# A change to a kernel

A Trainium2 kernel in Tile. Each change is traced through the code before it is run; then its result is given, and at the end why.

## The inputs

From the reference program:

~~~python
D_MODEL = 1024
BATCH = 1
SEQ = 256
DEPTH = 2
CHUNK = 64
Q_BLOCK = 128
P_DIM = 256
MLA_HEADS = 8
MLA_NOPE = 64
MLA_ROPE = 32
MLA_V = 64
Q_LORA = 256
KV_LORA = 256
ROPE_BASE = 10000.0
SB_HEADS = 8
SB_DIM = 64
FOX_HEADS = 16
FOX_DIM = 64
D_FF = ((-(-8 * D_MODEL // 3)) + 255) // 256 * 256
DEEPNORM_ALPHA = (2.0 * DEPTH) ** 0.25
DEEPNORM_BETA = (8.0 * DEPTH) ** -0.25
N_EVEN = (DEPTH + 1) // 2
N_ODD = DEPTH // 2
IN_A = Q_LORA + KV_LORA + MLA_ROPE
IN_B = 3 * SB_HEADS * SB_DIM
IN_C = 3 * FOX_HEADS * FOX_DIM + FOX_HEADS
MIX_A = MLA_HEADS * MLA_V + SB_HEADS * SB_DIM
MIX_C = FOX_HEADS * FOX_DIM
DEPTH_2 = 1
D_MIX = D_MODEL
RET_HEADS = 4
RET_DK = 128
RET_DV = 128
RET_CHUNK = 128
NSA_HEADS = 8
NSA_KV_GROUPS = 2
NSA_HPG = NSA_HEADS // NSA_KV_GROUPS
NSA_DH = 64
CMP_LEN = 32
CMP_STRIDE = 16
CMP_HID = 256
SEL_BLOCK = 64
SEL_TOPN = 16
WINDOW = 512
FORCED_SCORE = 1e9
ROPE_THETA = 10000.0
PEER_HEADS = 8
PEER_NKEYS = 128
PEER_TOPK = 16
PEER_DQ = 256
def setup_inputs(seed=0):
    out = dict(first_inputs(seed))
    for name, value in second_inputs(seed + 1).items():
        if name != "x":
            out[name + "_2"] = value
    return out
def setup_inputs(seed=0):
    import zlib
    import numpy as np
    out = dict(_drawn_inputs(seed))
    spreads = {}
    factors = {'a_q_norm': 8.0,
     'a_kv_norm': 8.0,
     'ple_b_gate': 8.0,
     'b_ada_2': 3.448,
     'g_norm_mix_2': 8.0,
     'pe_cmp_k_2': 8.0,
     'pe_cmp_v_2': 8.0,
     'w_cmp_k1_2': 3.569,
     'b_cmp_k1_2': 8.0,
     'w_cmp_k2_2': 3.546,
     'b_cmp_v1_2': 40.966,
     'g_norm_ffn_2': 7.647,
     'g_norm_final_2': 7.789}
    for name, (base, spread) in spreads.items():
        noise = np.random.default_rng([zlib.crc32(name.encode()), seed]).standard_normal(out[name].shape)
        drawn = base * np.exp(spread * noise) if base else spread * noise
        out[name] = __import__('jax').numpy.asarray(drawn.astype(out[name].dtype))
    for name, factor in factors.items():
        out[name] = (out[name] * factor).astype(out[name].dtype)
    return out
~~~

## The kernel

This version passes the check below. Parts that the changes do not touch are left out, as marked.

~~~python
import math
from contextlib import ExitStack
import numpy as np
import concourse.bass as bass
import concourse.tile as tile
from concourse import mybir
from concourse.ap import dram_disjoint_views
F32 = mybir.dt.float32
F32R = mybir.dt.float32r
BF = mybir.dt.bfloat16
U32 = mybir.dt.uint32
I32 = mybir.dt.int32
AF = mybir.ActivationFunctionType
ALU = mybir.AluOpType
AX = mybir.AxisListType
PSUM = bass.MemoryType.PSUM
DRAM = bass.MemoryType.DRAM
NEG = -1e30
# ... lines 19 to 25 stand in the diff
DFF = 2816
NF = DFF // 128
W2C = [4, 4, 4, 4, 4, 2]
A_GROUPS = [352, 352, 352]
C_GROUPS = [400, 384, 256]
M_GROUPS = [384, 408, 512, 512, 512, 512, 512]
VEC = {}
_n = 0
for _k, _w in (("ln1g0", 8), ("ln1b0", 8), ("ln2g0", 8), ("ln2b0", 8), ("ln1g1", 8), ("ln1b1", 8),
               ("ln2g1", 8), ("ln2b1", 8), ("qn", 2), ("kvn", 2), ("gmix", 8), ("gffn", 8),
               ("bada", 48), ("c", 8), ("pek", 16), ("pev", 16)):
    VEC[_k] = (_n, _w)
    _n += _w
NVEC = _n
ROWS = ["ln1g0", "ln1b0", "ln2g0", "ln2b0", "pleb0", "ln1g1", "ln1b1", "ln2g1", "ln2b1", "pleb1",
        "bga1", "bga2", "gfin", "misc"]
CON = {}
CON_W = {}
for _c, _items in (("conP", (("ident", 128), ("ones", 128), ("iota", 128))),
                   ("con0", (("chunk", 128), ("pastT", 128), ("past01", 128), ("negtri", 128), ("mlatab", 256),
                             ("mlac", 64), ("mlas", 64))),
                   ("con1", (("causal", 128), ("cumu", 256), ("foxab", 4))),
                   ("conM", (("causal2", 128), ("retc", 256), ("rets", 256), ("nsac", 128), ("nsas", 128),
                             ("dmat", 1024), ("cmask", 32), ("csel", 8), ("cblk", 512), ("fold", 32)))):
    _n = 0
    for _k, _w in _items:
        CON[_k] = (_c, _n, _w)
        _n += _w
    CON_W[_c] = _n
def constants():
    f = np.float32
    out = {c: np.zeros((128, n), f) for c, n in CON_W.items()}
    def put(k, a):
        c, o, w = CON[k]
        a = np.asarray(a, f)
        out[c][:a.shape[0], o:o + w] = a.reshape(a.shape[0], w)
    i = np.arange(128)
    put("ident", np.eye(128))
    put("ones", np.ones((128, 128)))
    for k in ("causal", "causal2"):
        put(k, np.where(i[None, :] <= i[:, None], 0.0, NEG))
    put("chunk", np.where(i[None, :] // 64 <= i[:, None] // 64, 0.0, NEG))
    past = i[:, None] < i[None, :]
    put("pastT", np.where(past, 0.0, NEG))
    put("past01", past)
    put("negtri", -(i[:, None] >= i[None, :]).astype(f))
    put("cumu", np.arange(128)[:, None] <= np.arange(256)[None, :])
    def rope(dim):
        inv = (1.0 / (f(10000.0) ** (np.arange(0, dim, 2, dtype=f) / f(dim)))).astype(f)
        ang = (np.arange(256, dtype=f)[:, None] * inv[None, :]).astype(f)
        return np.cos(ang), np.sin(ang)
    def tok(a):
        return a.reshape(2, 128, -1).transpose(1, 0, 2)
    c, s = rope(32)
    put("mlac", tok(np.concatenate([c, c], 1)))
    put("mlas", tok(np.concatenate([-s, s], 1)))
    put("mlatab", np.concatenate([np.ones((64, 256)), c.T, c.T, -s.T, s.T], 0))
    c, s = rope(128)
    put("retc", tok(np.concatenate([c, c], 1)))
    put("rets", tok(np.concatenate([-s, s], 1)))
    c, s = rope(64)
    put("nsac", tok(np.concatenate([c, c], 1)))
    put("nsas", tok(np.concatenate([-s, s], 1)))
    dm = np.zeros((128, 4, 256))
    d = np.arange(256)[None, :] - np.arange(128)[:, None]
    for h in range(4):
        lg = np.log1p(-(2.0 ** (-5.0 - h)))
        dm[:, h] = np.where(d >= 0, np.exp(np.where(d >= 0, d, 0) * lg), 0.0) * 128.0 ** -0.5
    put("dmat", dm)
    put("iota", np.broadcast_to(i, (128, 128)))
    ab = np.zeros((32, 4))
    ab[0::2] = [0.0, 1.0, -8.0, 0.0]
    ab[1::2] = [8.0, 0.0, 0.0, 1.0]
    put("foxab", ab)
    t = np.arange(256).reshape(2, 128).T
    n = np.arange(16)
    cm = np.where((16 * n + 31 <= t[:, :, None]) & (n < 15), 0.0, NEG)
    put("cmask", cm)
    put("fold", i[:, None] % 32 == np.arange(32)[None, :])
    put("csel", i[:, None] // 16 == np.arange(8)[None, :])
# ... lines 106 to 124 left out
def prep(z):
# ... lines 126 to 157 left out
    for l in range(2):
# ... lines 159 to 162 left out
        for h in range(2):
            k = 0
            for i, n in enumerate(W2C):
# ... lines 166 to 178 left out
    for i, a in enumerate([np.concatenate([kc, ks, kw], 1), np.concatenate([vc, vs, vw, gt.reshape(D, 24)], 1), nq, rq, rk, rv, rg]):
# ... lines 180 to 191 left out
    o["up"] = np.ascontiguousarray(z["peer_up_2"][0])
# ... lines 193 to 199 left out
        for nm in ("ln1", "ln2"):
# ... lines 201 to 213 left out
        for nm in ("ln1", "ln2"):
# ... lines 215 to 227 left out
def build(tc, nc, I, out, dbg=None):
    P = 128
    es = ExitStack()
    cp = es.enter_context(tc.tile_pool(name="cp", bufs=1))
    wp = es.enter_context(tc.tile_pool(name="wp", bufs=1))
    xp = es.enter_context(tc.tile_pool(name="xp", bufs=2))
# ... lines 234 to 237 left out
    def nm(s):
        cnt[0] += 1
        return f"{s}_{cnt[0]}"
    def acc():
        return ps.tile([P, 512], F32, tag="acc", name=nm("acc"))
    def mt():
        return ps.tile([P, 512], F32, tag="mt", name=nm("mt"))
# ... lines 245 to 259 left out
    ga = cp.tile([P, 2, D], F32, name="ga")
# ... lines 261 to 265 left out
    def load(src, n, part, lo_eng=None, before=None, behind=None):
# ... lines 267 to 274 left out
        for o in range(0, n, part):
            hi = wp.tile([P, 1024], F32R, tag="wh", name=nm("wh"), bufs=4)
            lo = wp.tile([P, 1024], F32R, tag="wl", name=nm("wl"), bufs=4)
            eng = dve if lo_eng is None else lo_eng[(o // part) % len(lo_eng)]
            i = act.copy(hi[:, :part], r[:, o:o + part])
            j = eng.tensor_sub(lo[:, :part], r[:, o:o + part], hi[:, :part].bitcast(F32))
# ... lines 281 to 290 left out
    class Ordered:
        def __init__(self, eng, on):
            self.eng, self.on, self.last = eng, on, None
        def __getattr__(self, name):
            f = getattr(self.eng, name)
            def issue(*args, **kw):
                inst = f(*args, **kw)
                if self.on:
                    after(inst, self.last)
                self.last = inst
# ... lines 301 to 312 left out
    def mm3(o, lh, ll, rh, rl, first, last):
        mm(o, lh, rh, start=first, stop=False)
        mm(o, lh, rl, start=False, stop=False)
        mm(o, ll, rh, start=False, stop=last)
# ... lines 317 to 320 left out
        if dbg is not None and key in dbg:
# ... lines 322 to 330 left out
    def csl(half):
        return slice(half * 512, (half + 1) * 512)
# ... lines 333 to 337 left out
    def token_major(T, srcs, widths_kc, n, cb, K=8, hook=None, tail=0, before=None, lo_eng=None, behind=None,
                    between=None):
        banks = [acc(), acc()]
        last = []
        k = 0
        for src, kc in zip(srcs, widths_kc):
            for h, l in load(src, kc * n, 2 * n, lo_eng, None if k else before, behind):
                for kk in range(2):
# ... lines 346 to 348 left out
                    if k >= K - tail:
                        last.append((k, h[:, s], l[:, s]))
# ... lines 351 to 354 left out
        for tt in range(2):
            if tt and between:
                between()
            for k, h, l in last:
# ... lines 359 to 375 left out
        after(act.activation(r, var, AF.Sqrt, bias=eps, scale=scale), prev)
        dve.reciprocal(r, r)
        return r
    def transposed(src, g=None, b=None, between=None):
        T = T_tiles(range(4))
        ms = [mt().rearrange("p (k t) -> p k t", k=2) for _ in range(4)]
        for tt in range(2):
# ... lines 383 to 387 left out
        if g is None:
            for j in range(4):
                T["last"] = put_hl(*T[j], ms[j])
            return T
        for j0 in (0, 2):
# ... lines 393 to 404 left out
            for j, t in zip((j0, j0 + 1), ts):
                if j:
                    T["last"] = put_hl(*T[j], t)
        return T
    def halves_T(src, g=None, b=None):
        T = T_tiles(range(4))
        ms = []
        def half(tt):
            if not ms:
                ms.extend(mt().rearrange("p (k t) -> p k t", k=2) for _ in range(4))
# ... lines 415 to 417 left out
            for j in range(4):
# ... lines 419 to 430 left out
                T["last", tt] = T["last"] = put_hl(h, l, t)
# ... lines 432 to 435 left out
    def layer_norm(r, grow, brow, between=None):
        parts = (slice(0, 384), slice(384, 768))
        rest = slice(768, D)
        for tt in range(2):
            st = sp.tile([P, 2, 6], F32, tag="st", name=nm("st"), bufs=2)
            mv = sp.tile([P, 3], F32, tag="mv", name=nm("mv"))
            for hh in range(2):
                dve.bn_stats(st[:, hh], r[:, tt, csl(hh)])
# ... lines 444 to 458 left out
        for half in range(2):
# ... lines 460 to 463 left out
    def new_x():
        return xp.tile([P, 2, D], F32, tag="x", name=nm("x"))
    def residual(x, r):
        def cb(tt, half, b):
            dve.scalar_tensor_tensor(r[:, tt, csl(half)], x[:, tt, csl(half)], ROOT2, b, op0=ALU.mult, op1=ALU.add)
        return cb
    def logits(q, k, mask, rows=128):
        banks = [mt(), mt()]
# ... lines 472 to 487 left out
    def transposeP(pt):
        outs = []
        for j in range(2):
            m = mt()
# ... lines 492 to 527 left out
    def act_set(i, prev=None):
        prev = prev or act.last
# ... lines 530 to 559 left out
    def ada_sum(g, a):
        br = row("bga1" if g == 2 else "bga2") if g in (2, 5) else None
        for hh in range(2):
            m = acc()
            if br is not None:
                mm(m, C("ones"), a[:, csl(hh)], start=True, stop=True)
                ada["adds"].append((ga[:, g // 3, csl(hh)], m, br[:, csl(hh)]))
# ... lines 567 to 573 left out
    def square_sum(x, tt, half):
        sq = sp.tile([P, 512], BF, tag="sqd", name=nm("sqd"), bufs=1)
        act.activation(sq, x[:, tt, csl(half)], AF.Square, accum_out=sqs[:, tt, half:half + 1])
    def rms_rows(x, xn, tt):
# ... lines 578 to 580 left out
        rooted = act.last
        i = dve.tensor_scalar(xn[:, tt, csl(0)], x[:, tt, csl(0)], rs, None, op0=ALU.mult)
        act.activation(xn[:, tt, csl(1)], x[:, tt, csl(1)], AF.Copy, scale=rs)
# ... lines 584 to 592 left out
    def ple_proj(half):
        (h, lo), (wh, wl) = ple["x"], ple["w"]
        for tt in range(2):
            b = acc()
            for k in range(2):
                mm3(b, h[:, k, tsl(tt)], lo[:, k, tsl(tt)], wh[:, csl(k)], wl[:, csl(k)], k == 0, k == 1)
            after(act.copy(ple["out"][:, tt, csl(half)], b), normed[0])
    def ffn_ple(x, l, ada_ids, gb):
        with tc.tile_pool(name=f"ff{l}", bufs=1) as fp:
# ... lines 602 to 605 left out
            ada["gate"] = T["last"]
# ... lines 607 to 619 left out
            r = new_x()
# ... lines 621 to 636 left out
            r2 = new_x()
            mark = ple["mark"] = {}
            def cbp(tt, half, b):
                t = fp.tile([P, 512], F32, tag="plet", name=nm("plet"), bufs=2)
                mark["b", tt] = dve.tensor_add(t, b, br[:, csl(half)])
# ... lines 642 to 644 left out
                dve.tensor_mul(t, t, pr[:, tt, csl(half)])
                mark["x", tt] = dve.tensor_add(r2[:, tt, csl(half)], t, r[:, tt, csl(half)])
# ... lines 647 to 652 left out
            halves(T, f"pg_{l}", cbp, between=lambda: half_T(1),
                   behind=[(None, normed[2])] * 2 + [(None, T["last", 0])] * 2)
# ... lines 655 to 662 left out
    x = new_x()
    identb = cp.tile([P, P], BF, name="identb")
    sc = cp.tile([P, 8], F32, name="sc")
    def load_x_T(j):
        s = csl(j)
# ... lines 668 to 676 left out
    with tc.tile_pool(name="a0", bufs=1) as hp:
# ... lines 678 to 689 left out
        with tc.tile_pool(name="a0p", bufs=1) as pp0:
# ... lines 691 to 717 left out
            def small_T(xn, g, tag):
                m = mt().rearrange("p (k t) -> p k t", k=2)
# ... lines 720 to 742 left out
            mkr = mt()
# ... lines 744 to 767 left out
        with tc.tile_pool(name="a0a", bufs=2) as ap:
# ... lines 769 to 783 left out
            def sb_z(m, j, a, last):
                q, k = QK[j][a * 64:(a + 1) * 64, 0], QK[j][a * 64:(a + 1) * 64, 1]
                mm(m[:, 0:256], k[:, 0:128], q, start=True, stop=last)
                mm(m[:, 256:384], k[:, 128:256], q[:, 128:256], start=last, stop=last)
            def sb_soft(j):
                SBS[j] = []
                ms = [mt(), mt()]
# ... lines 791 to 803 left out
            def sb_att(j):
                ATT[j] = []
                for a in range(2):
                    s = SBS[j][a]
                    m2 = mt()
# ... lines 809 to 835 left out
            r = new_x()
# ... lines 837 to 844 left out
    with tc.tile_pool(name="a1", bufs=1) as hp:
# ... lines 846 to 868 left out
        def rest_T():
            ada_sum(*ada["late"].pop(0))
            half_T(1)
            ada_adds(T["last"])
# ... lines 873 to 875 left out
        m = mt()[:32]
# ... lines 877 to 913 left out
        r = new_x()
# ... lines 915 to 926 left out
    def make(eng, first=None):
# ... lines 928 to 935 left out
        after(eng.tensor_sub(lo, r, hi.bitcast(F32)), first)
# ... lines 937 to 940 left out
    with tc.tile_pool(name="a2", bufs=1) as hp:
# ... lines 942 to 949 left out
        def rope_tm(b, nh, d, cc, s_):
            A = hp.tile([P, 512], F32, tag="ropeA", name=nm("rA"), bufs=2)[:, :nh * d].rearrange("p (h d) -> p h d", h=nh)
# ... lines 952 to 954 left out
            dve.tensor_mul(A, bv, cc[:, None, :].to_broadcast([P, nh, d]))
            dve.tensor_mul(Bt[:, :, :hd], bv[:, :, hd:], s_[:, None, :hd].to_broadcast([P, nh, hd]))
            dve.tensor_mul(Bt[:, :, hd:], bv[:, :, :hd], s_[:, None, hd:].to_broadcast([P, nh, hd]))
            return A, Bt
# ... lines 959 to 966 left out
        def cbm0(tt, b):
            A, Bt = rope_tm(b, 6, 64, ctab("nsac", tt), ctab("nsas", tt))
            for d in range(2):
                pool_.tensor_add(kvc[:, 0, tt, :, d], A[:, 0:2], Bt[:, 0:2])
            pool_.tensor_add(ksw[:, tt].rearrange("p a (g d) -> p (a g) d", g=2), A[:, 2:6], Bt[:, 2:6])
# ... lines 972 to 976 left out
        def cbm2(tt, b):
            A, Bt = rope_tm(b, 8, 64, ctab("nsac", tt), ctab("nsas", tt))
            pool_.tensor_add(nqr[:, tt].rearrange("p (h d) -> p h d", h=8), A, Bt)
        def cbm3(tt, b):
            act.activation(sg[:, tt], b, AF.Silu)
        def cbrope(dst):
            def f(tt, b):
                A, Bt = rope_tm(b, 4, 128, ctab("retc", tt), ctab("rets", tt))
                pool_.tensor_add(dst[:, tt].rearrange("p (h d) -> p h d", h=4), A, Bt)
# ... lines 986 to 988 left out
        def tr4(dst, srcs):
            m = mt()
            for i, s in enumerate(srcs):
# ... lines 992 to 1000 left out
        def blocks(n):
            c2 = hp.tile([P, 2, 256], F32, tag="c2", name=nm("c2"))
            m = mt().rearrange("p (g t) -> p g t", g=2)
# ... lines 1004 to 1023 left out
        def hidden_sum(n):
            four = hp.tile([P, 256], F32, tag="hid4", name=nm("hid4"))
            act.copy(four, HID[n])
            b = mt()[:32, :256]
# ... lines 1028 to 1033 left out
        def compressed_T(n):
            hid = HID[n]
            hidT = hp.tile([P, 2, 128], F32, tag="hidT", name=nm("hidT"))
            m = mt()
# ... lines 1038 to 1043 left out
        def compressed(n):
# ... lines 1045 to 1047 left out
            m = mt()
# ... lines 1049 to 1063 left out
        def cmp_logits(tt):
            m = mt()[:, :128]
# ... lines 1066 to 1083 left out
        def cmp_T():
            m = mt()
# ... lines 1086 to 1104 left out
        py = []
# ... lines 1106 to 1111 left out
        def ret_scores(h_):
            m = mt()
# ... lines 1114 to 1141 left out
        def ret_out(y):
            oT.update(T_tiles((2, 3)))
            for j2 in range(2):
                m = mt()
# ... lines 1146 to 1173 left out
            return f
        def first():
            compressed(1)
            PT = transposeP(PS.pop(0))
            cmp_logits(0)
            cmp_logits(1)
            nsa_logits(1)
            nsa_pv(0, PT)
        group8(T, "m_g3", 512, cbrope(rqk[0]), hook={1: lambda: (compressed(0), compressed_T(1)), 2: first, 6: step(1, cmp_T)})
        group8(T, "m_g4", 512, cbrope(rqk[1]), hook={2: step(2), 4: lambda: ret_T(0), 6: step(3)})
        group8(T, "m_g5", 512, cbv, hook={2: step(4), 4: lambda: ret_T(1), 6: step(5)})
        def scores(*hs):
            return lambda: [ret_scores(h) for h in hs]
        group8(T, "m_g6", 512, cbm3, hook={2: scores(0, 1), 4: step(6), 6: scores(2, 3)})
        py += [acc(), acc()]
        for h_ in range(4):
            ret_pv(h_)
        y = ret_norm()
        step(7)()
        xm = new_x()
        act_set(3)
        def cbo(tt, half, b):
            t = hp.tile([P, 512], F32, tag="ropeA", name=nm("mo"), bufs=2)
            mark["b", tt] = dve.tensor_mul(t, b, ga[:, 0, csl(half)])
            mark["x", tt] = dve.tensor_add(xm[:, tt, csl(half)], t, x[:, tt, csl(half)])
            square_sum(xm, tt, half)
            if half:
                mark["n", tt], _ = rms_rows(xm, x, tt)
        halves(oT, "m_out", cbo, hook={4: lambda: ret_out(y)})
    dump("x4", xm)
    for first in (mark["x", 0], mark["n", 0]):
        make(dve, first)
    T = transposed(x, am[:, 1], modT[:, 2], between=lambda: ada_sum(5, last_ada[0]))
    ada_adds(T["last"])
    x = xm
    pp = es.enter_context(tc.tile_pool(name="pp", bufs=1))
    NE, NA = 64, 24
    cnt_b = []
    store = {}
    nxt = [0]
    spare = []
    def block(n=512):
        return pp.tile([P, 516], F32, tag="A", name=nm("A"), bufs=NA)[:, :n]
    def quarters(A):
        return A.rearrange("p (q w) -> p q w", q=4)[:, :, 0:128]
    def keep(e, home=None):
        if NA0 <= e < NB0:
            store[e] = home if home is not None else block(516)
            return quarters(store[e])
        store[e] = home[:, 0:512] if home is not None else spare.pop(0) if spare else block()
        return store[e].rearrange("p (q w) -> p q w", q=4)
    def feed(eng, lag):
        while order and freed and freed[0] <= now[0] - lag:
            freed.pop(0)
            make(eng)
    def down_steps():
        A, b = keep(TURN[nxt[0]]), acc()
        nxt[0] += 1
        for a in range(2):
            h, l = made.pop(0)
            for k in range(8):
                xh, xl = T[k // 2]
                mm3(b[:, a * 256:(a + 1) * 256], h[:, tsl(k)], l[:, tsl(k)], xh[:, k % 2], xl[:, k % 2], k == 0, k == 7)
                if k == 7:
                    freed.append(now[0])
                    if a:
                        act.activation(A, b.rearrange("p (q w) -> p q w", q=4), AF.Gelu_apprx_tanh)
                yield
    run = [None, 0]
    def fill(n, eng, lag):
        now[0] += 1
        feed(eng, lag)
        for _ in range(n):
            if run[1] == 0:
                if nxt[0] == NST:
                    return
                run[:] = [down_steps(), 16]
            next(run[0])
            run[1] -= 1
    def more_down(w=None):
# ... lines 1254 to 1260 stand in the diff
    with tc.tile_pool(name="rp", bufs=1) as rp:
        sk = [block() for _ in range(4)]
        for i, s in enumerate(sk):
            nc.sync.dma_start(s, I["sk"][:, csl(i)])
        idx = rp.tile([P, 2, 16, 8, 4], BF, name="idxf")
        vals = block().rearrange("p (a h s k) -> p a h s k", a=2, h=8, s=2)
        tv = rp.tile([P, 8, 16], F32, name="tv")
        tj = rp.tile([P, 8, 16], U32, name="tj")
        iu = block().bitcast(U32).rearrange("p (a h s k) -> p a h s k", a=2, h=8, s=2)
        slotw = rp.tile([P, P], F32, name="slotw")
        slotb = rp.tile([P, 2, P, 4], BF, name="slotb")
        slotp = rp.tile([P, P, 3, 4], BF, name="slotp")
        iota1 = rp.tile([P, P], BF, name="iota1")
        iota4 = rp.tile([P, 16, 4], BF, name="iota4")
        oh2 = xp.tile([P, 2, 16, 128], BF, tag="x", name="oh2")
        cand = xp.tile([P, 8, 112], F32, tag="row", name="cand", bufs=2)
        L2 = xp.tile([P, 2, 8, P], BF, tag="row", name="L2", bufs=2)
        def top16(rows):
            for v, vout, iout in rows:
                dve.max(vout[:, 0:8], v)
            for v, vout, iout in rows:
                dve.max_index(iout[:, 0:8], vout[:, 0:8], v)
            for v, vout, iout in rows:
                dve.match_replace(v, vout[:, 0:8], v, -3e38)
            for v, vout, iout in rows:
                dve.max(vout[:, 8:16], v)
            for v, vout, iout in rows:
                dve.max_index(iout[:, 8:16], vout[:, 8:16], v)
        def query(c, w):
            q = block()
            act.copy(q, feat_pair(T, w=w, by_k=c == 0))
            return q.rearrange("p (a t) -> p a t", a=2)
        def scores(c, q):
            m = mt()
            for tt in range(2):
                for p_ in range(2):
                    mm(m[:, tsl(tt * 2 + p_)], q[:, p_, tsl(tt)], sk[c // 2][:, tsl(2 * (c % 2) + p_)], start=True, stop=True)
            S = block()
            act.copy(S, m)
            return S.rearrange("p (a b n) -> p a b n", a=2, b=2)
        def key_rows(c, S):
            return [(S[:, tt, p_], vals[:, tt, c, p_], iu[:, tt, c, p_]) for tt in range(2) for p_ in range(2)]
        def pair_rows(tt, c, n=1):
            v, o = vals[:, tt, c:c + n], cand[:, c:c + n]
            dve.tensor_add(o[:, :, 0:64].rearrange("p h (a b) -> p h a b", a=4),
                           v[:, :, 0, 0:4, None].to_broadcast([P, n, 4, 16]),
                           v[:, :, 1, None, :].to_broadcast([P, n, 4, 16]))
            dve.tensor_add(o[:, :, 64:112].rearrange("p h (a b) -> p h a b", a=12),
                           v[:, :, 0, 4:16, None].to_broadcast([P, n, 12, 4]),
                           v[:, :, 1, None, 0:4].to_broadcast([P, n, 12, 4]))
            return [(cand[:, i], tv[:, i], tj[:, i]) for i in range(c, c + n)]
        def slots(tt):
            for p_ in range(2):
                act.copy(idx[:, p_], iu[:, tt, :, p_].rearrange("p h r -> p r h")[:, :, :, None].to_broadcast([P, 16, 8, 4]))
            ev = block()[:, 0:384].rearrange("p (a h k) -> p a h k", a=3, h=8)
            w = ev[:, 2]
            fill(8, dve, 1)
            dve.tensor_sub(w, tv, tv[:, :, 0:1].to_broadcast([P, 8, 16]))
            act.activation(w, w, AF.Exp)
            ab_ = block().bitcast(U32).rearrange("p (a n) -> p a n", a=4)
            abf = rp.tile([P, 5, 128], BF, tag="abf", name=nm("abf"))
            j = tj.rearrange("p h k -> p (h k)")
            for i, (n, op) in enumerate(((4, ALU.logical_shift_right), (2, ALU.logical_shift_right),
                                         (15, ALU.bitwise_and), (3, ALU.bitwise_and))):
                dve.tensor_scalar(ab_[:, i], j, n, None, op0=op)
            dve.tensor_copy(abf[:, 0:4], ab_)
            far = abf[:, 4]
            dve.tensor_scalar(far, abf[:, 0], 4.0, None, op0=ALU.is_ge)
            dve.tensor_scalar(abf[:, 1], abf[:, 1], -12.0, None, op0=ALU.add)
            dve.tensor_sub(abf[:, 1::2], abf[:, 1::2], abf[:, 0:4:2])
            dve.tensor_mul(abf[:, 1::2], abf[:, 1::2], far[:, None, :].to_broadcast([P, 2, 128]))
            dve.tensor_add(abf[:, 0:4:2], abf[:, 0:4:2], abf[:, 1::2])
            fill(6, dve, 1)
            ohs = []
            for p_ in range(2):
                oh = oh2[:, p_]
                dve.tensor_tensor(oh.rearrange("p r (a b) -> p r a b", b=4),
                                  abf[:, 2 * p_].rearrange("p (a b) -> p a b", b=4)[:, None].to_broadcast([P, 16, 32, 4]),
                                  iota4[:, :, None, :].to_broadcast([P, 16, 32, 4]), op=ALU.is_equal)
                oh4 = oh.rearrange("p r (h k d) -> p (r h) k d", h=8, d=4)
# ... lines 1341 to 1351 left out
            for p_, oh in enumerate(ohs):
                dve.tensor_add(ev[:, p_].rearrange("p h k -> p (h k)"), oh[:, 0], oh[:, 1])
            return ev
        def slots_T(tt, ev):
            m = mt()
# ... lines 1357 to 1366 left out
        def gen_chunk(ch):
            stg = rp.tile([P, P, 16], F32, tag="stg", name=nm("stg"), bufs=2)
            for q8 in range(2):
# ... lines 1370 to 1376 left out
                for q4 in range(2):
# ... lines 1378 to 1382 left out
                    m = mt()
                    for i in range(4):
# ... lines 1385 to 1387 left out
                        mm(cnt_b[0][:, ch // 8 * NJ:(ch // 8 + 1) * NJ], R[:, 4 * q4 + i], L[:, 4 * q4 + i, 2 * NA0:2 * NB0],
# ... lines 1389 to 1393 left out
        for _ in range(2):
            make(dve, T["last"])
# ... lines 1396 to 1412 left out
        for tt in range(2):
# ... lines 1414 to 1434 left out
    dve.on = False
    mp_ = es.enter_context(tc.tile_pool(name="mp", bufs=2))
    W = 257
    Pd = nc.dram_tensor("Pd", (NJ * P, W), F32, kind="Internal").ap()
    Pv = dram_disjoint_views(Pd, NJ)
    wk = xp.tile([P, 1024], F32, tag="row", name="wk", bufs=2)
    Mf, uf = wk[:, 0:2 * NJ].bitcast(BF), wk[:, 784:784 + NJ].bitcast(BF)
    M = Mf.rearrange("p (c j) -> p c j", c=4)
    totf = wk[:NJ, 224:480].bitcast(BF)
    totb = totf.rearrange("p (c t) -> p c t", c=4)
    pr = wk[:, 224:224 + 4 * NJ]
    posi = wk[:, 672:672 + NJ].bitcast(U32)
    u2 = uf.rearrange("p (b j) -> p b j", b=2)
    few = wk[:, 784:792]
# ... lines 1449 to 1451 left out
    pool_.iota(pid[:, 0:1].bitcast(I32), pattern=[[0, 1]], base=0, channel_multiplier=1)
    act.copy(oneb, C("ones"))
    dve.tensor_copy(pid[:, 1:2], pid[:, 0:1].bitcast(I32))
    dve.tensor_scalar(tri, C("iota"), pid[:, 1:2], None, op0=ALU.is_gt)
    dve.tensor_scalar(uf, cnt_b[0][:, 0:2 * NJ], 0.5, None, op0=ALU.is_gt)
    dve.tensor_mul(M[:, 1], u2[:, 0], u2[:, 1])
    dve.tensor_sub(M[:, 0:3:2], u2, M[:, 1, None, :].to_broadcast([P, 2, NJ]))
    dve.tensor_sub(M[:, 3], oneb[:, :NJ], u2[:, 0])
    dve.tensor_sub(M[:, 3], M[:, 3], M[:, 2])
    b = mt()
    for c in range(4):
        mm(b[:NJ, tsl(c)], M[:, c], oneb, start=c == 0, stop=c == 3)
    act.copy(totf, b[:NJ])
# ... lines 1465 to 1468 left out
    def load_gates():
        if groups:
            g = groups.pop(0)
            gates[g] = mp_.tile([P, 2048], F32, tag="sg", name=nm("G"), bufs=3).rearrange("p (c e t) -> p c e t", c=16, e=8)
            nc.sync.dma_start(gates[g], Gd[:, :, 8 * g:8 * g + 8, :].rearrange("c p e t -> p c e t"))
    def weigh(e):
        G, A = gates[e // 4], store[e]
        free = not NA0 <= e < NB0
        for a in range(2):
            i = 2 * e + a
            g = G[:, :, i % 8].rearrange("p (b c) t -> p b c t", b=2)
            o = A.rearrange("p (q w) -> p q w", q=4)[:, 2 * a:2 * a + 2, 0:128].rearrange("p b (c t) -> p b c t", c=8)
            dve.tensor_mul(o, o, g)
            if not free:
                pool_.iota(A[:, 258 * a + 128:258 * a + 129].bitcast(I32), pattern=[[0, 1]], base=i * P,
                           channel_multiplier=1)
        if free:
            return
        for a in range(2):
            j = 2 * (e - NA0) + a
            nc.gpsimd.indirect_dma_start(Pv[j], bass.IndirectOffsetOnAxis(ap=posi[:, j:j + 1], axis=0),
                                         A[:, 258 * a:258 * a + W], None)
        store.pop(e)
    def hl_pair():
        return (mp_.tile([P, 2, 256], F32R, tag="ph", name=nm("ph")),
                mp_.tile([P, 2, 256], F32R, tag="pl", name=nm("pl")))
    def parts(r, used=(0, 1)):
        ws = {}
        for a in used:
            h = wp.tile([P, 1024], F32R, tag="wh", name=nm("wh"), bufs=4)
            l = wp.tile([P, 1024], F32R, tag="wl", name=nm("wl"), bufs=4)
            put_hl(h, l, r[:, a * 1024:(a + 1) * 1024])
            ws[a] = (h, l)
        return ws
    def up(banks, ph, pl, u, a, tt, half, first, last):
        mm3(banks[tt][half], ph[:, a, tsl(tt)], pl[:, a, tsl(tt)], u[a][0][:, csl(half)], u[a][1][:, csl(half)],
            first, last)
    def static_parts(e):
        ph, pl = hl_pair()
        put_hl(ph, pl, store.pop(e).rearrange("p (a t) -> p a t", a=2))
        r = wp.tile([P, 2048], F32, tag="wr", name=nm("wr"), bufs=4)
        nc.sync.dma_start(r.rearrange("p (a d) -> p a d", a=2),
                          I["up"][2 * e * P:(2 * e + 2) * P].rearrange("(a p) d -> p a d", a=2))
        return ph, pl, parts(r)
    def static_up(e, ph, pl, u, first=False):
        for a in range(2):
            for tt in range(2):
                for half in range(2):
                    up(upb, ph, pl, u, a, tt, half, first and a == 0, False)
    def row_parts(i, used):
        tts = set(used[0]) | set(used[1])
        tiles = [a for a in range(2) if used[a]]
        o, n = (0, W) if len(tts) == 2 else (128 * min(tts), 129)
        Pc = block(516).rearrange("p (a w) -> p a w", a=2)
        a0, a1 = tiles[0], tiles[-1] + 1
        nc.sync.dma_start(Pc[:, a0:a1, o:o + n],
                          Pd[(2 * i + a0) * P:(2 * i + a1) * P, o:o + n].rearrange("(a p) w -> p a w", p=P))
        if i % 7 < 3:
            r = mp_.tile([P, 2048], F32, tag="sg", name=nm("wr"), bufs=3)
        else:
            r = wp.tile([P, 2048], F32, tag="wr", name=nm("wr"), bufs=4)
        for a in tiles:
            nc.gpsimd.indirect_dma_start(r[:, a * 1024:(a + 1) * 1024], None, I["up"],
                                         bass.IndirectOffsetOnAxis(ap=Pc[:, a, 128:129].bitcast(U32), axis=0))
        ph, pl = hl_pair()
        b0, b1 = min(tts), max(tts) + 1
        v = Pc.rearrange("p a (b w) -> p a b w", b=2)[:, a0:a1, b0:b1, 0:128]
        put_hl(*(x.rearrange("p a (b t) -> p a b t", b=2)[:, a0:a1, b0:b1] for x in (ph, pl)), v)
        return ph, pl, parts(r, tiles)
    def row_up(i, used):
        ph, pl, u = row_parts(i, used)
        for a in range(2):
            for tt in used[a]:
                for half in range(2):
                    up(upb, ph, pl, u, a, tt, half, False, False)
    w29 = load(I["dn"][TURN[nxt[0]]], 2048, 1024)
    b = mt()
    mm(b[:, :4 * NJ], tri, Mf, start=True, stop=False)
    for c in range(4):
        o = b[:, c * NJ:(c + 1) * NJ]
        mm(o, totb[:, c], tri[:NJ, :NJ], start=False, stop=False)
        for c_ in range(c):
            mm(o, totb[:, c_], oneb[:NJ, :NJ], start=False, stop=False)
        mm(b[:, 4 * NJ + c:4 * NJ + c + 1], totb[:, c], oneb[:NJ, 0:1], start=False, stop=c == 3)
    dve.tensor_mul(pr, Mf, b[:, :4 * NJ])
    dve.tensor_add(pr[:, 0:2 * NJ], pr[:, 0:2 * NJ], pr[:, 2 * NJ:4 * NJ])
    dve.tensor_add(posi, pr[:, 0:NJ], pr[:, NJ:2 * NJ])
# ... lines 1556 to 1566 stand in the diff
    def blocks_of(j):
        return [tt for tt, t in ((0, j < T0), (1, T1 <= j < T2)) if t]
    early = {6: 4, 12: 5, 19: 0}
    dve.on = True
    last, total, steps = 0, len(work), NB0 - nxt[0] + 1
    for k in range(NE - nxt[0]):
        more_down(None if k else w29)
        while work and work[0] < max(nxt[0] - 1, NST) and total - len(work) < (k + 1) * total // steps:
            weigh(work.pop(0))
            if len(work) % 4 == 2:
                load_gates()
        if k in early:
            e = early[k]
            static_up(e, *static_parts(e), first=k == min(early))
    while work:
        weigh(work.pop(0))
    dve.on = False
    for e in (1, 2, 3):
        static_up(e, *static_parts(e))
    order_ = [(i, (blocks_of(2 * i), blocks_of(2 * i + 1))) for i in range(NJ // 2)]
    two = [x for x in order_ if len(x[1][0]) + len(x[1][1]) == 4]
    one = [x for x in order_ if 0 < len(x[1][0]) + len(x[1][1]) < 4]
    one = [x for xs in zip(one[:len(one) // 2], one[len(one) // 2:]) for x in xs] + one[2 * (len(one) // 2):]
    seq = []
    while two or one:
        if two:
            seq.append(two.pop(0))
        if one:
            seq.append(one.pop(0))
    rest = list(range(NB0, NE - 1))
    gap = len(seq) // (len(rest) + 1)
    for n, q in enumerate(seq):
        row_up(*q)
        if rest and n % gap == gap - 1:
# ... lines 1601 to 1631 stand in the diff
                up(upb, ph, pl, u, a, tt, half, False, a == 1)
            s = csl(half)
            dve.tensor_mul(xf[:, tt, s], upb[tt][half], ga[:, 1, s])
            dve.tensor_add(xf[:, tt, s], xf[:, tt, s], x[:, tt, s])
            square_sum(xf, tt, half)
        ss = sp.tile([P, 1], F32, tag="ss", name=nm("ss"))
        dve.tensor_add(ss, sqs[:, tt, 0:1], sqs[:, tt, 1:2])
        rs = rstd_of(ss, eps6, 1.0 / D, [P, 1])
        for half in range(2):
            s = csl(half)
            dve.tensor_mul(xg[:, tt, s], xf[:, tt, s], gfin[:, s])
            if half:
                act.activation(xg[:, tt, s], xg[:, tt, s], AF.Copy, scale=rs)
            else:
                dve.tensor_scalar(xg[:, tt, s], xg[:, tt, s], rs, None, op0=ALU.mult)
            (nc.scalar if half else nc.sync).dma_start(out[tt, :, s], xg[:, tt, s])
    es.close()
def kernel(**inputs):
    import concourse.bacc as _bacc
    from concourse.bass_utils import run_bass_kernel_spmd as _run
    arrays = prep(inputs)
    nc = _bacc.Bacc("TRN2", target_bir_lowering=False, num_devices=1)
    ins = {k: nc.dram_tensor(k, v.shape, mybir.dt.from_np(v.dtype), kind="ExternalInput").ap() for k, v in arrays.items()}
    out = nc.dram_tensor("out_dram", (2, 128, D), F32, kind="ExternalOutput").ap()
    with tile.TileContext(nc) as tc:
        build(tc, nc, ins, out)
    r = _run(nc, [arrays], core_ids=[0])
    return r.results[0]["out_dram"].reshape(1, 256, D)
~~~

## The check

Each version is built for the chip and then run in the instruction-level simulator with its race detector on. The run must end, and the outputs must be finite and agree with the reference within bounds. A version can fail by a data race, a semaphore race, a deadlock, NaN or inf, wrong values, a read of memory that it has not written, or a refusal by the build. The simulator fills memory that was never written with NaN and refuses most reads of bytes that still belong to an earlier tile. Tile gives a tile its slot at its first write; tiles of one tag take their slots in the order in which the code first writes them, while other ready work may be reordered; a deadlock over slots is found when the kernel is built. The race detector takes semaphore waits and drains, with what follows from them, as order. Queue order serves between TensorE's matmuls and transposes, except in the row-tile case below; on another engine it does not order a compute instruction's write after an earlier compute instruction's read, whatever the distance. It also counts as data races, when nothing orders them, two engines on one PSUM bank and 32-partition quadrant, reads included; two matmuls from different row tiles of one tiling mode into one bank and quadrant; and two Pool instructions in which different Q7 cores both read or both write the same 16 partitions, the cores being counted from each operand's start partition. A wait on an engine's compute instruction covers its earlier compute instructions. Most reads of SBUF or PSUM bytes last written under another tensor's name are refused, padding included.

## Change 1, to the kernel above

~~~diff
--- before.py
+++ after.py
@@ -19,7 +19,8 @@
 TAIL = 8
 NST, NA0, NB0 = 28, 6, 62
 NJ = 2 * (NB0 - NA0)
-T0, T1, T2 = 71, 24, 96
+T0, T1, T2 = 62, 24, 90
+T0M, T2M = 72, 97
 TURN = list(range(NA0, NST)) + list(range(NA0)) + list(range(NST, 64))
 ROOT2 = 4.0 ** 0.25
 D = 1024
@@ -1254,7 +1255,7 @@
         e = TURN[nxt[0]]
         nxt[0] += 1
         w = w or load(I["dn"][e], 2048, 1024)
-        A = keep(e, mp_.tile([P, 516], F32, tag="B", name=nm("B"), bufs=2) if e >= 30 and e % 8 >= 6 else None)
+        A = keep(e, mp_.tile([P, 516], F32, tag="B", name=nm("B"), bufs=2) if e in (30, 31, 62, 63) else None)
         act.activation(A, feat_pair(T, bank=mt, w=w).rearrange("p (q w) -> p q w", q=4), AF.Gelu_apprx_tanh)
     Gd = dr.tile([16, P, P, 16], F32, name="Gd")
     dve.on = True
@@ -1556,11 +1557,13 @@
     dve.tensor_copy(few[:, 0:4], b[:, 4 * NJ:4 * NJ + 4])
     dve.tensor_add(few[:, 1:2], few[:, 1:2], few[:, 0:1])
     dve.tensor_add(few[:, 2:3], few[:, 2:3], few[:, 1:2])
-    for i, (n, op) in enumerate(((T1, ALU.is_lt), (T0, ALU.is_gt), (T2, ALU.is_gt))):
-        dve.tensor_scalar(few[:, i:i + 1], few[:, i:i + 1], 128.0 * n, None, op0=op)
+    for o, i, n, op in ((3, 1, T0, ALU.is_gt), (4, 2, T2, ALU.is_gt), (0, 0, T1, ALU.is_lt), (1, 1, T0M, ALU.is_gt),
+                        (2, 2, T2M, ALU.is_gt)):
+        dve.tensor_scalar(few[:, o:o + 1], few[:, i:i + 1], 128.0 * n, None, op0=op)
+    flags = few[:, 5:7].bitcast(I32)
+    dve.tensor_add(flags[:, 0:1], few[:, 3:4], few[:, 4:5])
     dve.tensor_add(few[:, 0:1], few[:, 0:1], few[:, 1:2])
-    flag = few[:, 4:5].bitcast(I32)
-    dve.tensor_add(flag, few[:, 0:1], few[:, 2:3])
+    dve.tensor_add(flags[:, 1:2], few[:, 0:1], few[:, 2:3])
     for _ in range(2):
         load_gates()
     upb = [[acc(), acc()], [acc(), acc()]]
@@ -1601,31 +1604,39 @@
             static_up(rest[0], *static_parts(rest.pop(0)))
     e = NE - 1
     ph, pl, u = static_parts(e)
-    v = nc.values_load(flag[0:1, 0:1])
     engines = (pe, dve, act, pool_)
-    for eng in engines:
-        eng.last = None
-    with tc.If(v > 0, preferred_fallthrough_block=False):
-        more = [[mt(), mt()], [mt(), mt()]]
-        out_of = [(i, [[tt for tt in range(2) if tt not in blocks_of(2 * i + a)] for a in range(2)]) for i in range(NJ // 2)]
+    def left_out(flag, covered, asked):
+        need = lambda j: [tt for tt in asked(j) if tt not in covered(j)]
+        out_of = [(i, [need(2 * i), need(2 * i + 1)]) for i in range(NJ // 2)]
         out_of = [(i, used) for i, used in out_of if used[0] or used[1]]
         todo = [[(i, a) for i, used in out_of for a in range(2) if tt in used[a]] for tt in range(2)]
-        for i, used in out_of:
-            ph_, pl_, u_ = row_parts(i, used)
-            for a in range(2):
-                for tt in used[a]:
-                    for half in range(2):
-                        up(more, ph_, pl_, u_, a, tt, half, (i, a) == todo[tt][0], (i, a) == todo[tt][-1])
-        for tt in range(2):
-            for half in range(2):
-                t = block()
-                dve.tensor_mul(t, more[tt][half], ga[:, 1, csl(half)])
-                dve.tensor_add(x[:, tt, csl(half)], x[:, tt, csl(half)], t)
-    for eng in engines:
-        eng.last = None
+        v = nc.values_load(flag)
+        for eng in engines:
+            eng.last = None
+        with tc.If(v > 0, preferred_fallthrough_block=False):
+            more = [[mt(), mt()], [mt(), mt()]]
+            for i, used in out_of:
+                ph_, pl_, u_ = row_parts(i, used)
+                for a in range(2):
+                    for tt in used[a]:
+                        for half in range(2):
+                            up(more, ph_, pl_, u_, a, tt, half, (i, a) == todo[tt][0], (i, a) == todo[tt][-1])
+            for tt in range(2):
+                for half in range(2):
+                    t = block()
+                    dve.tensor_mul(t, more[tt][half], ga[:, 1, csl(half)])
+                    dve.tensor_add(x[:, tt, csl(half)], x[:, tt, csl(half)], t)
+        for eng in engines:
+            eng.last = None
+    def wider(j):
+        return [tt for tt, t in ((0, j < T0M), (1, T1 <= j < T2M)) if t]
+    left_out(flags[0:1, 0:1], blocks_of, wider)
+    left_out(flags[0:1, 1:2], wider, lambda j: [0, 1])
     gfin = row("gfin")
+    dve.on = True
     act_set(3)
-    xf, xg = new_x(), new_x()
+    xf = new_x()
+    xg = xf
     for tt in range(2):
         for half in range(2):
             for a in range(2):
~~~

### Trace

1. The hunks in order.
 - Constants: T0 71→62, T2 96→90, T1 stays 24; new T0M=72, T2M=97. These steer `blocks_of`, `seq` and the thresholds.
 - `more_down`: pool tag "B" (2 slots) now serves only e in (30, 31, 62, 63). Blocks 38, 39, 46, 47, 54, 55 move to tag "A" (NA=24).
 - Flags: `few` columns 0..4 are rewritten by five compares; two int32 flags sit in `few[:, 5:7]`.
 - Tail: `left_out` is called twice, with two `values_load`, two `tc.If`, and four `mt()` banks each.
 - `dve.on = True` is set before `act_set(3)`; `xg = xf` replaces a second tile of tag "x".

2. Main coverage. NJ = 2*(62-6) = 112, so i runs 0..55. `blocks_of(j)` gives tt 0 for j<62 and tt 1 for 24<=j<90. Then i=0..11 needs tt 0 only, i=12..30 needs both, i=31..44 needs tt 1 only, and i>=45 needs none and is filtered by `0 < len(...)`. `two` has 19 entries and `one` has 26, zipped 13 with 13; `seq` has 45. `rest = list(range(62, 63))`, so `gap = 45 // 2 = 22`; at n=21 block 62 is popped, and at n=43 `if rest and` stops it. The accumulation still ends with e=63 at `a == 1`. It closes.

3. Can "A" run out of slots? The loop starts at TURN[28]=28 if `nxt[0]` is 28; the lines that leave it there, and the start of `work`, are left out. With total 56, steps = 62-28+1 = 35, so weighings done before trip k come to about 1.6k, against one new block per trip. Let L be the "A" tiles live before k=0.
 - k=0: L+1. k=1: L+2-1 = L+1.
 - k=2 and 3 take 30 and 31 in "B".
 - k=10 (e=38, newly in "A"): allocations 11-2 = 9, weighings 16 of which at most 2 are in "B", so at most L+9-14 = L-5.
 - k=27 (e=55): 28-2 = 26 allocations against 43-2 = 41 frees, so L-15.
 The peak is at k=0..1, where the change moves nothing. If `nxt[0]` starts at 29, k=9 gives 10-2 = 8 against 14-2 = 12. The guard `work[0] < max(nxt[0] - 1, NST)` could delay weighings, but the added tiles come where the count has fallen well under its peak. Closed, subject to the unseen order of `work`.

4. Does "B" stall? Tiles 30 and 31 are released after their scatters; 62 is made at k=34, when about 54 of 56 weighings precede it in code. The old code already needed one of 30 and 31 weighed before 38, and the other before 39. Demand on "B" only falls. `home[:, 0:512]` still fits e=62 and 63, and `block(516)` has the layout that the scatter's `258 * a:258 * a + W` needs: columns 0..127, id at 128, 129..256, then the same from 258. Column 257 is never read.

5. Flag bytes. `few = wk[:, 784:792]` has eight columns; `pr` ends at 672 and `posi` at 784, so columns 5 and 6 lie inside `few` and hit neither. They overlap `uf`, whose reads end with the M lines; the same tile carries the dependencies. After the running sums few0 = n0, few1 = n0+both, few2 = n0+both+n1. Compares in order: few3 = few1 > 7936; few4 = few2 > 11520; few0 = few0 < 3072; few1 = few1 > 9216; few2 = few2 > 12416. Is a column overwritten before its second reader? `(3, 1, T0...)` reads few1 before `(1, 1, T0M...)` rewrites it, and likewise few2; few3 held the unused-class total, which nothing reads later. Tile tracks the write-after-read pairs. `flags[:, 0:1]` takes few3+few4 before anything changes them; `flags[:, 1:2]` takes the three others. The int32 outputs are 0..3, exact, in SBUF and 4-byte aligned.

6. Do the two branches cover everything once?
 - First call: tt 0 gets j=62..71, tt 1 gets j=90..96.
 - Second call: tt 0 gets 72..111, tt 1 gets 0..23 and 97..111.
 Together with step 2 each pair (j, tt) occurs once. If few1 exceeds 72*128 it also exceeds 62*128, so both branches run; n0 below 24*128 triggers the second alone, which holds tt 1's blocks 0..23. Rows not needing a half are zero there through the gates, so a skipped branch loses nothing.

7. Odd block in a branch: i=48 in the first call has used = [[1], []]. `tiles = [0]`, (o, n) = (128, 129), which includes the id column; `parts(r, [0])` makes u[0] only and a=1 loops over nothing. `todo[1]` runs (45,0) to (48,0), `todo[0]` (31,0) to (35,1). In the second call i=48 is [[0], [0, 1]], so (0, 257) and both tiles. Start and stop fall on the first and last product of each bank in both calls; the Trainium skill's PSUM page asks for the flag that clears the bits on the first product of a group, and each group has its own bank. All four `more` banks are written before `dve.tensor_mul(t, more...)`.

8. Slots across the branches. `static_parts(63)` takes two "wh", two "wl" and one "ph"/"pl" pair, which the products after both read. Inside, each `parts` call takes at most two of 4, and `hl_pair` one of 2: likely it fits. The four `mt` banks of the first branch are read out before it ends, so the second can take them; `upb` holds four `acc` banks, a separate tag. A tile of the second branch may wait on one in a branch not taken, but an If is scheduled as a unit, and the reads of `x` after the old If needed that same join. Tile issues these waits.

9. Are the flags alive at the second `values_load`? They are in `wk`, tag "row". The next tile of that tag in code is `gfin`, after both calls, and Tile releases `wk` only after all its accessors, the second `values_load` among them. `eng.last = None` before and after each If keeps manual edges from crossing a branch.

10. Could `dve.on = True` make a cycle? The chain makes VectorE work follow code order, and `dve.last` is None when it starts. Before, `xg`, written in trip tt=0, could need the slot of `x`, still read in tt=1; under the chain that would be a deadlock. With `xg = xf` only `x` and `xf` hold the two "x" slots, `oh2` having been used up. Code order is then a valid order: sums, squares, root, reciprocal, scaling.

11. Is the in-place tail right? `dve.tensor_mul(xg[:, tt, s], xf[:, tt, s], gfin[:, s])` writes exactly what it reads. `square_sum(xf, tt, half)` reads xf earlier on ScalarE, and `rs` comes from `sqs`. Is unscaled xf read later? No: tt=1 writes another region, and the only readers left are the scaling by `rs`, which is in place too, and the output DMA. The partial-overlap warning of the Trainium skill's VectorE page concerns shifted operands; output and input here are the same bytes. Closed.

12. Weighing. No fault has been found. The riskiest new accesses are the slots under the ordered VectorE tail, closed by `xg = xf`, and the six blocks moved to "A", closed by the falling count of step 3. What remains open is the unseen `work` order and the builder's handling of a second If. The forecast is that the version passes.

Verdict before the run: it passes the check (chance of passing: 86 in 100).

### Result

The version passed the check.

## Why change 1 passed

A near version deadlocked:

~~~text
DeadlockException: Deadlock detected!
Tile x_2986_19211 (needed by I-19237, InstTensorTensor from kernel.py::298) is waiting for a slot of tag 'x' of pool 'xp' (bufs=2); all of that tag's slots are held by x_1435_8588, x_2985_19210.
If the tiles on a line above must be live at the same time, raise bufs= for their tag or give some of them another tag.
  line 1666, in kernel: with tile.TileContext(nc) as tc:
~~~

From that version to this one:

~~~diff
--- before.py
+++ after.py
@@ -1636,5 +1636,6 @@
     dve.on = True
     act_set(3)
-    xf, xg = new_x(), new_x()
+    xf = new_x()
+    xg = xf
     for tt in range(2):
         for half in range(2):
~~~

The riskiest place is the output tail, not the new branches. Tag `x` has two slots (`xp`, `bufs=2`). On entry one holds the tile bound by `x = xm`, still needed by `dve.tensor_add(xf[:, tt, s], xf[:, tt, s], x[:, tt, s])` for tt=1. The other goes to `xf`.

With `dve.on = True`, `Ordered` ties each VectorE instruction behind the previous one in code order. The tt=0 write `dve.tensor_mul(xg[:, tt, s], xf[:, tt, s], gfin[:, s])` therefore precedes the tt=1 read of `x`. A separate `xg` would need a third slot at that write: its slot comes from `x`, whose last reader is chained behind the same write.

The near version shows this. Tile `x_2986_19211` is wanted by an `InstTensorTensor` issued in `Ordered`, while `x_1435_8588` and `x_2985_19210` hold both slots; likely these are `xg`, `xm` and `xf` in that order. `xg = xf` removes the third tile. The original kernel had separate tiles but set `dve.on = False` before the tail, so tt=1's reads of `x` could be scheduled before `xg`'s first write.

Writing in place is sound: `square_sum` reads each half before it is overwritten, and both operands are the same bytes. The deciding rule is slots at first write, which the check states, plus the chain, which the code shows; the message bears both out.

On a chip. No chip run of this version is shown, and a pass in the simulator leaves that open.

The trace in hindsight. The forecast was right. Step 10 decided it: it named `xg`'s slot held by `x` under the chain, which the near version's message confirms. A wrong premise is the total of 56 in step 3, and with it "54 of 56" in step 4. `weigh` has a `free` branch for blocks outside 6..61, its only calls take entries of `work`, and `static_parts` applies no gates itself, so `work` must hold those eight blocks too, 64 in all. Weighing one of them frees no slot until `static_parts` pops it. Even with 0..5 all weighed early, and with `nxt[0]` starting at 28, k=10 gives at most L+9-(18-6-2) = L-1 and k=27 at most L+26-(49-6-2) = L-15, so the conclusion of step 3 holds. Recounted: 26 + 19 = 45 entries in `seq`; gap 22; thresholds 7936, 11520, 3072, 9216, 12416; first branch j=62..71 and 90..96, second 72..111, 0..23 and 97..111; and, if `nxt[0]` starts at 28, weighings 16 and 43 at k=10 and 27 for a total of 56, but 18 and 49 for 64.

Step 3 rested on the unseen `work`, step 9 on the unseen body of `row`, and step 8 partly on how Tile treats an If. The pass settles for the build that slots suffice for "A", "B" and the second If; whether the check's inputs enter either branch is not shown.

To carry over. When an engine's stream is newly chained in code order, check each first write of a tile against the pool's slots: the last reader of the tile it must replace may not stand later in the same chain.
